# Three attention and mixing layers over split float32 matrix products

A Trainium2 kernel in raw Bass, and a series of changes to it. Each change is traced through the code, then its result is given.

SP streams weight subs into four `RAW` slots; ACT rounds each into `WH`, DVE forms the remainder `WL`, and PE multiplies the high and low parts against high and low activations into two `GP` blocks of PSUM. After each sub PE, ACT and DVE may each run a tick of attention work. PE writes logits to the two `LOG` banks, DVE adds bias and takes maxima, ACT exponentiates, and PE transposes through `PT` and accumulates in `OP`. DVE then scales the result, which returns through `PT` to `TF` and is split into `GH` and `GL`. Counting semaphores order the engines, `step` orders DVE against itself, and the norms pass from PE sums to a DVE variance, an ACT root and a DVE Newton step.

## The inputs

The reference program's inputs, by name, type and shape:

~~~text
x: float32 [1, 256, 2048]
rel_bias: float32 [32, 32]
even_norm: float32 [1, 2048]
even_w_in: float32 [1, 2048, 5328]
even_pool_w: float32 [1, 4, 256, 256]
even_pool_scale: float32 [1, 1024]
even_q_gain: float32 [1, 64]
even_k_gain: float32 [1, 64]
even_w_out: float32 [1, 2048, 2048]
odd_norm: float32 [1, 2048]
odd_w_in: float32 [1, 2048, 4608]
odd_q_gain: float32 [1, 64]
odd_k_gain: float32 [1, 64]
odd_sinks: float32 [1, 32]
odd_w_out: float32 [1, 2048, 2048]
norm_mix_g_2: float32 [1, 2048]
w_in_2: float32 [1, 2048, 14336]
gate_b_2: float32 [1, 6144]
rel_table_2: float32 [32, 8]
w_attn_o_2: float32 [1, 1024, 2048]
lru_conv_w_2: float32 [1, 4, 1024]
lru_conv_b_2: float32 [1, 1024]
lru_wa_2: float32 [1, 8, 128, 128]
lru_ba_2: float32 [1, 1024]
lru_wx_2: float32 [1, 8, 128, 128]
lru_bx_2: float32 [1, 1024]
lru_lambda_2: float32 [1, 1024]
w_lru_o_2: float32 [1, 1024, 2048]
sc_conv_w_2: float32 [1, 3, 1024]
w_sc_o_2: float32 [1, 1024, 2048]
w_out_2: float32 [1, 2048, 2048]
norm_mlp_g_2: float32 [1, 2048]
w_mlp_up_2: float32 [1, 2048, 8192]
w_mlp_down_2: float32 [1, 8192, 2048]
final_g_2: float32 [2048]
~~~

## The kernel

This version passes the check below. Parts that the changes do not touch are left out, as marked.

~~~python
import math
from contextlib import ExitStack, contextmanager
import numpy as np
import concourse.bass as bass
from concourse import mybir
F32 = mybir.dt.float32
F32R = mybir.dt.float32r
ALU = mybir.AluOpType
ACT = mybir.ActivationFunctionType
AX_X = mybir.AxisListType.X
P = 128
T = 256
D = 2048
NT = D // P
HALF = NT // 2
UNIT = HALF * T
EPS = 1e-6
NEG = -1.0e30
SUB = 1024
AHEAD = 4
BLK = 4 * P
DSA_HEADS, SWA_HEADS, MOBA_HEADS = 16, 32, 8
HD = 64
MHD = 128
TOPK = 64
TAKEN = -3.0e38
FUTURE = -1.0e38
ROWS = 384
LN1P_TERMS = 11
POOL_WINDOWS = (2, 4, 8, 16)
# ... lines 31 to 34 left out
MIX_BLOCKS = L3_BLOCKS + 48
OUT_BLOCKS = MIX_BLOCKS + 8
# ... lines 37 to 40 left out
L2_SUMS = (10, 20, 34, 52)
L2_VAR = (11, 21, 35, 52)
L2_ROOT = (11, 21, 35, 53)
L2_START = (13, 27, 41, 55)
L3_CONV, L3_GATES, L3_LRU, L3_SC = 28, 48, 59, 48
L1_OUT_TILES = (8, 9, 10, 11, 0, 1, 2, 3, 4, 5, 6, 7, 12, 13, 14, 15)
SMALL = {}
N_SMALL = 0
for _name, _n in (("g_even", NT), ("g_odd", NT), ("g_mix", NT), ("g_mlp", NT), ("g_final", NT),
                  ("pool_scale", HALF), ("dsa_q", 1), ("dsa_k", 1), ("swa_q", 1), ("swa_k", 1),
                  ("gate_b", 3 * NT), ("conv_w", 4 * HALF), ("conv_b", HALF), ("ba", HALF),
                  ("bx", HALF), ("lam", HALF), ("sc_w", 3 * HALF), ("sinks", SWA_HEADS)):
    SMALL[_name] = N_SMALL
    N_SMALL += _n
class Count:
    def __init__(self, sem):
        self.sem, self.base, self.i, self.step = sem, 0, None, 0
    @property
    def value(self):
        return self.base if self.i is None else self.i * self.step + self.base
    def add(self, n=1):
        self.base += n
        return self.value
# ... lines 64 to 73 left out
class Attention:
    def __init__(self, heads, hd, row0, at):
        self.heads, self.hd, self.row0, self.at = heads, hd, row0, at
        self.per = 512 // (4 * hd)
        self.units = [(g * self.per + c, qt, c == self.per - 1)
                      for g in range(heads // 4 // self.per) for qt in (1, 0) for c in range(self.per)]
    def banks(self, u):
        return [[0, 2], [1, 3]]
    def packs(self, u):
        blocks = [(h, kt) for h in range(4) for kt in range(self.units[u][1] + 1)]
        return [blocks[k:k + 4] for k in range(0, len(blocks), 4)]
    def n_banks(self, u):
        return sum(len(self.banks(v)) for v in range(u))
    def n_packs(self, u):
        return sum(len(self.packs(v)) for v in range(u))
    def n_flushes(self, u):
        return sum(last for *_, last in self.units[:u])
    def due(self, tick):
        return [(u, tick - at, (tick - at - 7 - self.units[u][1]) if self.units[u][2] else None)
                for u, at in enumerate(self.at) if 0 <= tick - at <= 13]
    def gate_at(self, u):
        return 2 if u == len(self.units) - 1 or self.hd == MHD else 4 if (self.heads, u) == (SWA_HEADS, 9) else 3
def index_banks(qt):
    n = 4 // (qt + 1)
    return [[h0 + 2 * m + odd for m in range(n)] for h0 in range(0, DSA_HEADS, 2 * n) for odd in range(2)]
DSA = Attention(DSA_HEADS, HD, 0, [L1_ATTEND + 2 + n for n in (0, 4, 7, 10, 14, 18, 21, 24)])
SWA = Attention(SWA_HEADS, HD, DSA_HEADS,
                [start + n for start in L2_START for n in ((0, 4, 7, 10) if start < L2_START[3] else (0, 3, 6, 9))])
MOBA = Attention(MOBA_HEADS, MHD, DSA_HEADS + SWA_HEADS, [5, 12, 19, 26])
BEFORE = {}
_u = _b = _p = _f = 0
for _a in (DSA, SWA, MOBA):
    BEFORE[_a] = (_u, _b, _p, _f)
    _n = len(_a.units)
    _u, _b, _p, _f = _u + _n, _b + _a.n_banks(_n), _p + _a.n_packs(_n), _f + _a.n_flushes(_n)
def build(nc, x_in, w_in, small_in_dram, tables_in, onehot_in, const_in, out):
    n_subs = w_in.shape[0]
    bias_rows = nc.dram_tensor("bias_rows", [DSA_HEADS + SWA_HEADS + MOBA_HEADS, ROWS], F32, kind="Internal")
    place = [-(-nc.sbuf_base // 64) * 64]
    def fixed(name, shape, dt=F32):
        t = nc.alloc_sbuf_tensor_at(name, shape, dt, offset=place[0])
        place[0] += -(-4 * int(np.prod(shape[1:])) // 32) * 32
        assert place[0] <= nc.sbuf_usable_end, (name, place[0])
        return t
    def view(name, shape, offset, dt=F32):
        return nc.alloc_sbuf_tensor_at(name, shape, dt, offset=offset)
    with ExitStack() as ctx:
        def sem(name):
            return ctx.enter_context(nc.semaphore(name))
        X = fixed("X", [P, NT, T])
        RAW = fixed("RAW", [P, AHEAD, SUB])
        WH = fixed("WH", [P, AHEAD, SUB], F32R)
        WL = fixed("WL", [P, AHEAD, SUB], F32R)
        H2 = fixed("H2", [P, NT, 2, T], F32R)
        HH, HL = H2[:, :, 0, :], H2[:, :, 1, :]
        g_at = place[0]
        G2 = fixed("G2", [P, NT, 2, T], F32R)
        GH, GL = G2[:, :, 0, :], G2[:, :, 1, :]
        s_at = place[0]
        S = fixed("S", [P, 8 * HALF, T])
# ... lines 134 to 138 left out
        SQACC = fixed("SQACC", [P, 2, T])
        LO = fixed("LO", [P, 2, T])
        pts_at = place[0]
        pts = fixed("pts", [P, 2, 512])
        TF = fixed("TF", [P, 512])
# ... lines 144 to 153 left out
        def unit(k):
            return s_at + 4 * UNIT * k
        def gunit(k):
            return g_at + 4 * UNIT * k
        def col(name, k=0, n=1):
            a = SMALL[name] + k
            return small[:, a:a + n]
        TABS = view("TABS", [33, 96], unit(7) + 4 * 3 * ROWS)
        SQTMP = view("SQTMP", [P, 2, T], pts_at)
        ONEHOT = view("ONEHOT", [33, 3, ROWS], unit(6))
        ROWS_SB = view("ROWS_SB", [32, 3, ROWS], unit(7))
        EA, EB, KT1, IKT = S[:, 40, :], S[:, 41, :], S[:, 42, :], S[:, 43, :]
        V1 = view("V1", [P, 2, P], unit(5) + 16 * T)
        IW = view("IW", [P, 2, P], unit(5) + 20 * T)
        SCORE = view("SCORE", [P, 384], unit(5) + 24 * T)
        TOP8 = view("TOP8", [P, 2, 8], unit(5) + 30 * T)
        INV = view("INV", [P, 4, 16], unit(5) + 30 * T + 64)
        RELU = view("RELU", [P, 2, 512], gunit(0))
# ... lines 172 to 174 left out
        WINDOW = [view(f"WINDOW{k}", [P, HALF, T], gunit(k)) for k in range(2)]
# ... lines 176 to 184 left out
        SCH, SCL = SC2[:, :, 0, :], SC2[:, :, 1, :]
        XC2 = view("XC2", [P, HALF, 2, T], gunit(2), F32R)
        XCH, XCL = XC2[:, :, 0, :], XC2[:, :, 1, :]
        LRU_I = view("LRU_I", [P, HALF, T], gunit(2))
        LRU_A = view("LRU_A", [P, HALF, T], gunit(3))
        LRU_A2 = view("LRU_A2", [P, HALF, T], pts_at)
        LRU_M = S[:, 24:32, :]
        XC = S[:, 56:64, :]
        SP8 = view("SP8", [P, 8, HALF], rq_at)
        MIX = S[:, 0:16, :]
        SG = S[:, 16:18, :]
        MT = S[:, 20:22, :]
        YT = S[:, 22:24, :]
        UT = S[:, 0:2, :]
        UU = S[:, 4:6, :]
        LAST_SQ = S[:, 8:12, :]
        LBUF = {a: view(f"L{n}", [P, 2, 4, T], o) for n, (a, o) in
                enumerate(((DSA, unit(7)), (SWA, unit(5)), (MOBA, gunit(2))))}
        BBUF = {a: view(f"B{n}", [P, 2, 4, T], o) for n, (a, o) in
                enumerate(((DSA, unit(6)), (SWA, unit(6)), (MOBA, unit(7))))}
        GP = ctx.enter_context(nc.psum_tensor("GP", [P, 2, 4, T], F32))
        LOG = ctx.enter_context(nc.psum_tensor("LOG", [P, 2, 512], F32))
        PT = ctx.enter_context(nc.psum_tensor("PT", [P, 4, P], F32))
        OP = ctx.enter_context(nc.psum_tensor("OP", [P, 512], F32))
        def gate_sums(gate, n):
            if gate == 0:
                return LOG[:, n // 2, (n % 2) * T:(n % 2 + 1) * T]
            return OP[:, (n % 2) * T:(n % 2 + 1) * T] if n >= 2 else PT[:, 2 * n:2 * n + 2, :].rearrange("p b q -> p (b q)")
        def halves_of(block):
            return GP[:, block % 2].rearrange("p (n h) t -> p n h t", h=2)
# ... lines 215 to 250 left out
        def _(sp):
            for k in range(AHEAD):
                sp.dma_start(RAW[:, k, :], w_in[k]).then_inc(raw_full[k], 16)
            with sp.Fori(1, n_subs // AHEAD) as i:
                for k in range(AHEAD):
                    sp.wait_ge(lo_ready, AHEAD * i + (k + 1 - AHEAD))
                    sp.dma_start(RAW[:, k, :], w_in[AHEAD * i + k]).then_inc(raw_full[k], 16)
            for n in range(4):
                sp.wait_ge(out_ready, n + 1)
# ... lines 260 to 262 left out
        def _(pe):
            sub, blk = Count(subs_used), Count(psum_free)
            pt_free = [None]
            def three(o, wh, wl, r2, start, stop):
                pe.matmul(o, wh, r2[:, 0, :], start=start, stop=False, skip_group_check=True)
                pe.matmul(o, wh, r2[:, 1, :], start=False, stop=False, skip_group_check=True)
                return pe.matmul(o, wl, r2[:, 0, :], start=False, stop=stop, skip_group_check=True)
            def two(o, wh, wl, r2, start, stop):
                if stop:
                    pe.matmul(o[:, 1, :], wl, r2[:, 0, :], start=False, stop=False, skip_group_check=True)
                    return pe.matmul(o, wh, r2, start=False, stop=True, skip_group_check=True)
                pe.matmul(o, wh, r2, start=start, stop=False, skip_group_check=True)
                return pe.matmul(o[:, 1, :], wl, r2[:, 0, :], start=False, stop=False, skip_group_check=True)
            def take_sub():
                pe.wait_ge(lo_ready, sub.value + 1)
                return sub.base % AHEAD
            def open_block():
                if blk.base >= 2:
                    pe.wait_ge(psum_free, blk.value - 1)
                blk.add()
                return blk.base - 1
            def gemm(R2, nkt=NT, k0=0, ready=None, tiles=None, tick=None):
                ps = halves_of(open_block())
                for j in range(nkt // 4):
                    if ready is not None:
                        done, before, step = ready
                        pe.wait_ge(done, before + step * (j + 1))
                    slot = take_sub()
                    wh = WH[:, slot].rearrange("p (k n) -> p k n", k=4)
                    wl = WL[:, slot].rearrange("p (k n) -> p k n", k=4)
                    for k in range(4):
                        kt = 4 * j + k
                        if tiles is not None:
                            pe.wait_ge(hl_ready, tiles + kt + 1)
                        for n in range(2):
                            c = slice(n * P, (n + 1) * P)
                            mm = two(ps[:, n], wh[:, k, c], wl[:, k, c], R2[:, k0 + kt],
                                     start=(kt == 0), stop=(kt == nkt - 1))
                    mm.then_inc(subs_used, 1)
                    sub.add()
                    if tick:
                        tick(j)
            def gemm_pair(R2, tiles, waits, tick):
                halves, n = [], 0
                for b, pairs in ((0, range(6)), (1, range(6)), (0, (6, 7)), (1, (6, 7))):
                    if pairs[0] == 0:
                        halves.append(GP[:, open_block() % 2])
                    for j in pairs:
                        if b == 0 and j % 2 == 0:
                            pe.wait_ge(gl_ready, waits[j // 2])
                        slot = take_sub()
                        wh = WH[:, slot].rearrange("p (k n) -> p k n", k=2)
                        wl = WL[:, slot].rearrange("p (k n) -> p k n", k=2)
                        for k in range(2):
                            kt = tiles[2 * j + k]
                            for m in range(4):
                                c = slice(m * P, (m + 1) * P)
                                mm = three(halves[b][:, m], wh[:, k, c], wl[:, k, c], R2[:, kt],
                                           start=(j == 0 and k == 0 and m % 2 == 0), stop=(j == 7 and k == 1))
                        mm.then_inc(subs_used, 1)
                        sub.add()
                        tick(n)
                        n += 1
            def gemms(n, R2):
                with loop(pe, n, [(sub, 4 * AHEAD), (blk, 4)]):
                    for _ in range(4):
                        gemm(R2)
            def ssq(n):
                pe.wait_ge(sq_ready, n + 1)
                pe.matmul(OP[:, 0:T], ones[:, :], SQACC[:, 0, :], start=True, stop=False)
                pe.matmul(OP[:, 0:T], ones[:, :], SQACC[:, 1, :], start=False, stop=True)\
                  .then_inc(ssq_done, 1)
            def transposes(src, wait, done, free):
                pe.wait_ge(*wait)
                if pt_free[0]:
                    pe.wait_ge(*pt_free[0])
                for b, ap in enumerate(src):
                    mm = pe.transpose(PT[:, b, :], ap, ident[:, :])
                mm.then_inc(done, 1)
                pt_free[0] = free
            def attend(a, tick, q_of, k_of, v_of):
                u0, bank0, pk0, f0 = BEFORE[a]
                L = LBUF[a]
                for u, d, flush in reversed(a.due(tick)):
                    chunk, qt, _ = a.units[u]
                    nk, packs = P * (qt + 1), a.packs(u)
                    bank, pk, fl = bank0 + a.n_banks(u), pk0 + a.n_packs(u), f0 + a.n_flushes(u)
                    if d == 0:
                        for heads in a.banks(u):
                            if bank >= 2:
                                pe.wait_ge(log_free, bank - 1)
                            for m, h in enumerate(heads):
                                mm = pe.matmul(LOG[:, bank % 2, m * nk:(m + 1) * nk],
                                               q_of(4 * chunk + h, qt), k_of(4 * chunk + h, nk),
                                               start=True, stop=True, skip_group_check=True)
                            mm.then_inc(log_ready, 1)
                            bank += 1
                    if d - 5 in range(len(packs)):
                        k = d - 5
                        transposes([L[:, u % 2, h, kt * P:(kt + 1) * P] for h, kt in packs[k]],
                                   (p_ready, u0 + u + 1), pt_ready, (pt_taken, pk + k + 1))
                    if d - 6 in range(len(packs)):
                        k = d - 6
                        pe.wait_ge(pt_taken, pk + k + 1)
                        if k == 0 and chunk % a.per == 0 and fl:
                            pe.wait_ge(o_ready, fl)
                        for b, (h, kt) in enumerate(packs[k]):
                            c = (4 * (chunk % a.per) + h) * a.hd
                            mm = pe.matmul(OP[:, c:c + a.hd], pts[:, (pk + k) % 2, b * P:(b + 1) * P],
                                           v_of(4 * chunk + h, kt), start=(c == 0 and kt == 0),
                                           stop=(kt == qt), skip_group_check=True)
                        mm.then_inc(pv_done, 1)
                    if flush == 1:
                        transposes([o_sb[:, b * P:(b + 1) * P] for b in range(4)],
                                   (o_ready, fl + 1), ot_ready, (ot_taken, fl + 1))
            def bias_tables():
                pe.wait_ge(consts_in, 16 * 4)
                pe.wait_ge(psum_free, 1)
                for k, o in enumerate((LOG[0:32, 0, 0:ROWS], LOG[0:32, 1, 0:ROWS], OP[0:32, 0:ROWS])):
                    mm = pe.matmul(o, TABS[0:33, 32 * k:32 * k + 32], ONEHOT[0:33, k, :], start=True, stop=True)
                mm.then_inc(rows_done, 1)
            gemm(H2, tiles=0)
            pe.wait_ge(consts_set, 1)
            ssq(0)
            def half_rows(tile_of):
                return lambda h, qt: S[HD * (h % 2):HD * (h % 2) + HD, tile_of(h), qt * P:(qt + 1) * P]
            def index(n):
                if n == 0:
                    pe.wait_ge(psum_free, 5)
                if n >= 2:
                    pe.wait_ge(idx_free, n - 1)
                qt, heads = [(qt, heads) for qt in (1, 0) for heads in index_banks(qt)][n]
                nk = P * (qt + 1)
                for m, h in enumerate(heads):
                    r = slice(HD * (h % 2), HD * (h % 2) + HD)
                    mm = pe.matmul(LOG[:, n % 2, m * nk:(m + 1) * nk],
                                   S[r, h // 2, qt * P:(qt + 1) * P], IKT[r, 0:nk],
                                   start=True, stop=True, skip_group_check=True)
                mm.then_inc(idx_ready, 1)
            def tick1(n):
                if n == 2:
                    bias_tables()
                if n == 3:
                    transposes([(EA, EB)[b // 2][:, (b % 2) * P:(b % 2 + 1) * P] for b in range(4)],
                               (psum_free, 1), once["va_transposed"], (once["va_taken"], 1))
                if n == 5:
                    pe.wait_ge(once["ksq1"], 1)
                    pe.wait_ge(rows_copied, 1)
                    pe.matmul(LOG[:, 0, 0:T], ones[0:HD, :], KSQ1[0:HD, :], start=True, stop=True)\
                      .then_inc(once["ksq1_summed"], 1)
                if n - L1_INDEX - 1 in range(12):
                    index(n - L1_INDEX - 1)
                if n == L1_QUERIES + 2:
                    pe.wait_ge(once["q1_squared"], 1)
                    pe.wait_ge(idx_free, 12)
                    for qt in range(2):
                        for t in range(HALF):
                            c = DSA_HEADS * qt + 2 * t
                            mm = pe.matmul(LOG[:, 1, c:c + 2], SQ1[:, t, qt * P:(qt + 1) * P], pair[:, :],
                                           start=True, stop=True, skip_group_check=True)
                    mm.then_inc(once["q1_summed"], 1)
                if n == DSA.at[0]:
                    pe.wait_ge(once["dsa_operands"], 1)
                attend(DSA, n, half_rows(lambda h: HALF + h // 2),
                       lambda h, nk: KT1[HD * (h % 2):HD * (h % 2) + HD, 0:nk],
                       lambda h, kt: V1[:, kt, HD:2 * HD])
            for b in range(20):
                gemm(H2, tick=lambda j: tick1(4 * b + j))
            for half in range(2):
# ... lines 432 to 436 left out
                for g in range(2):
                    for k in range(2):
                        for n in range(2):
                            c = slice(n * P, (n + 1) * P)
                            kt = 4 * half + 2 * g + k
                            mm = three(ps[:, 2 * g + n], wh[:, g, k, c], wl[:, g, k, c], G2[:, kt],
                                       start=(k == 0 and n == 0), stop=(k == 1))
                mm.then_inc(subs_used, 1)
                sub.add()
                tick1(L1_POOL + half)
# ... lines 447 to 451 left out
            def tick2(n):
# ... lines 453 to 455 left out
                if n == 4:
                    pe.wait_ge(once["ksq2"], 1)
                    pe.wait_ge(log_free, BEFORE[SWA][1])
                    for a in range(2):
                        r = slice(HD * a, HD * a + HD)
                        mm = pe.matmul(LOG[r, 0, :].rearrange("p (a t) -> p a t", a=2), ones[r, 0:HD],
                                       KSQ2[r, :, :], start=True, stop=True, skip_group_check=True)
                    mm.then_inc(once["ksq2_summed"], 1)
                if n in L2_START:
                    pe.wait_ge(kv_head_ready, L2_START.index(n) + 1)
# ... lines 466 to 468 left out
                if n in L2_SUMS:
                    j = L2_SUMS.index(n)
                    pe.wait_ge(q2_squared, j + 1)
                    pe.wait_ge(*pt_free[0])
                    for qt in range(2):
                        for t in range(4):
                            c = 8 * qt + 2 * t
                            mm = pe.matmul(PT[:, 0, c:c + 2], SQ2[:, t, qt * P:(qt + 1) * P], pair[:, :],
                                           start=True, stop=True, skip_group_check=True)
                    mm.then_inc(q2_summed, 1)
                    pt_free[0] = (q2_taken, j + 1)
            for b in range(16):
                gemm(H2, tick=lambda j: tick2(4 * b + j))
            gemm_pair(G2, range(NT), (8, 10, 12, 14), lambda n: tick2(64 + n))
            gemms(1, G2)
# ... lines 484 to 496 left out
            def lru_gates(half):
                if half == 0:
                    pe.wait_ge(once["xc_lo"], 1)
                    pe.wait_ge(log_free, BEFORE[MOBA][1] + MOBA.n_banks(4))
                    pe.wait_ge(*pt_free[0])
                else:
# ... lines 503 to 539 left out
            for k in range(6):
# ... lines 541 to 543 left out
                mm = pe.matmul(OP[:, 0:T], ones[:, :], src, start=(k == 0), stop=(k == 5))
            mm.then_inc(ssq_done, 1)
        @block.scalar
        def _(act):
# ... lines 548 to 551 left out
            def splits(n, tick=None):
                for j in range(n):
                    slot = sub.base % AHEAD
                    act.wait_ge(raw_full[slot], raw[slot].add(16))
                    if sub.i is not None or sub.base >= AHEAD:
                        act.wait_ge(subs_used, sub.value - (AHEAD - 1))
                    act.activation(WH[:, slot], RAW[:, slot], ACT.Copy).then_inc(hi_ready, 1)
                    sub.add()
                    if tick:
                        tick(j)
            def block_splits(tick=None, subs=4):
                splits(subs, tick)
                act.wait_ge(subs_used, used.add(subs))
                if blk.base:
                    act.wait_ge(psum_free, blk.value)
                blk.add()
                act.activation(LO[:, :, :], halves_of(blk.base - 1)[:, :, 1, :], ACT.Copy).then_inc(lo_taken, 1)
            def wide_splits(n, tick=None):
                splits(n, tick)
                used.add(n)
                blk.add()
            def root(src, dst):
                act.wait_ge(var_ready, var.add())
                act.activation(dst, src, ACT.Sqrt).then_inc(std_ready, 1)
            def token_root():
                root(TF[:, 0:T], TF[:, T:])
            def h_hi(gain, t0, n, ready):
                act.wait_ge(*ready)
                for k in range(n):
                    act.activation(HH[:, bass.ds(t0 + k, 1), :], X[:, bass.ds(t0 + k, 1), :], ACT.Copy,
                                   scale=small[:, bass.ds(t0 + (SMALL[gain] + k), 1)]).then_inc(hh_ready, 1)
# ... lines 583 to 600 left out
            def residual_blocks(gain):
                with loop(act, 2, rounds) as i:
                    for b in range(4):
                        wide_splits(4)
                        h_hi(gain, 8 * i + 2 * b, 2, (psum_free, blk.value))
            def attend(a, tick):
                u0, _, pk0, f0 = BEFORE[a]
                L = LBUF[a]
                due = [(u, d, flush, a.units[u][0], a.units[u][1], f0 + a.n_flushes(u))
                       for u, d, flush in a.due(tick)]
                for u, d, flush, chunk, qt, fl in due:
                    if d - 5 in range(len(a.packs(u))):
                        k = pk0 + a.n_packs(u) + d - 5
                        act.wait_ge(pt_ready, k + 1)
                        if k >= 2:
                            act.wait_ge(pv_done, k - 1)
                        act.activation(pts[:, k % 2, :].rearrange("p (b q) -> p b q", b=4), PT[:, :, :],
                                       ACT.Copy).then_inc(pt_taken, 1)
                    if flush == 1:
                        act.wait_ge(ot_ready, fl + 1)
                        act.activation(TF[:, :].rearrange("p (b q) -> p b q", b=4), PT[:, :, :],
                                       ACT.Copy).then_inc(ot_taken, 1)
                for u, d, flush, chunk, qt, fl in due:
                    if d == 3:
                        nk = P * (qt + 1)
                        act.wait_ge(max_ready, u0 + u + 1)
                        c = 4 * (chunk % a.per)
                        if a is SWA:
                            act.activation(sink_e[:, fl % 2, c:c + 4], sink_d[:, u % 4, :], ACT.Exp)
                        for h in range(4):
                            ins = act.activation(L[:, u % 2, h, 0:nk], L[:, u % 2, h, 0:nk], ACT.Exp,
                                                 bias=neg_max[:, u % 4, h:h + 1],
                                                 accum_out=sums[:, fl % 2, c + h:c + h + 1])
                        ins.then_inc(p_ready, 1)
                for u, d, flush, chunk, qt, fl in due:
                    if flush == a.gate_at(u):
                        t0 = 4 * (a.n_flushes(u) // 2) + (HALF if a is DSA else 0)
                        act.wait_ge(ot_taken if a is MOBA else gated, fl + 1)
                        act.activation(GH[:, t0:t0 + 4, qt * P:(qt + 1) * P],
                                       TF[:, :].rearrange("p (b q) -> p b q", b=4), ACT.Copy).then_inc(gh_ready, 1)
            act.dma_start(small[:, :], small_in_dram).then_inc(small_in, 16)
            for n in range(4):
# ... lines 643 to 649 left out
            for n in range(4):
                t = slice(4 * n, 4 * n + 4)
                h_hi("g_even", 4 * n, 4, (x_in_sem[n], 16))
                splits(1)
                act.activation(S[:, 16 + 4 * n:20 + 4 * n, :], X[:, t, :], ACT.Square).then_inc(sq0_ready, 1)
            block_splits()
            token_root()
            def tick1(n):
                if n == 2:
                    act.wait_ge(psum_free, 1)
                    act.activation(KSQ1[0:HD, :], EA[0:HD, :], ACT.Square).then_inc(once["ksq1"], 1)
                if n == 6:
                    root(TF[:, 0:T], TF[:, T:])
                if n - L1_INDEX - 1 in range(12):
                    k = n - L1_INDEX - 1
                    act.wait_ge(idx_ready, k + 1)
                    if k >= 2:
                        act.wait_ge(relu_used, k - 1)
                    act.activation(RELU[:, k % 2, :], LOG[:, k % 2, :], ACT.Relu).then_inc(idx_free, 1)
                if n == L1_QUERIES:
                    act.wait_ge(psum_free, 9)
                    act.activation(SQ1[:, :, :], S[:, HALF:2 * HALF, :], ACT.Square).then_inc(once["q1_squared"], 1)
                if n == L1_QUERIES + 4:
                    root(TF[:, 0:32], TF[:, T:T + 32])
                attend(DSA, n)
                if n in L1_SILU:
                    half = L1_SILU.index(n)
                    act.wait_ge(psum_free, 15 + 2 * half)
                    g = S[:, 16 + 4 * half:20 + 4 * half, :]
                    act.activation(g, g, ACT.Silu).then_inc(silu1, 1)
                if n == L1_POOL - 5:
                    act.wait_ge(once["pooled"], 1)
                    act.activation(GH[:, 0:8, :], S[:, 0:8, :], ACT.Copy).then_inc(once["pooled_hi"], 1)
                if n in (L1_POOL - 8, L1_POOL):
                    half = n // L1_POOL
                    act.wait_ge(psum_free, L1_PROJ - 2 + 2 * half)
                    g = S[:, 32 + 4 * half:36 + 4 * half, :]
                    act.activation(g, g, ACT.Silu).then_inc(once["silu_pool"], 1)
# ... lines 688 to 734 left out
            def sc_hi(half):
                act.wait_ge(once[f"sc_ready{half}"], 1)
                t = slice(4 * half, 4 * half + 4)
                act.activation(SCH[:, t, :], S[:, 16 + 4 * half:20 + 4 * half, :], ACT.Copy)\
                   .then_inc(once[f"sc_hi{half}"], 1)
# ... lines 740 to 808 left out
            def hidden_hi(t0):
                act.wait_ge(psum_free, blk.value)
                act.activation(GH[:, bass.ds(t0, 2), :], UT, ACT.Square)
                act.activation(UU, UT, ACT.Square).then_inc(gh_ready, 1)
# ... lines 813 to 835 left out
        def _(dve):
# ... lines 837 to 841 left out
            def splits(n, tick=None):
                for j in range(n):
                    slot = sub.base % AHEAD
                    dve.wait_ge(hi_ready, sub.value + 1)
                    dve.tensor_tensor(WL[:, slot], RAW[:, slot], WH[:, slot].bitcast(F32), ALU.subtract)\
                       .then_inc(lo_ready, 1)
                    sub.add()
                    if tick:
                        tick(j)
            def step(ins):
                ins.then_inc(dve_step, 1)
                dve.wait_ge(dve_step, steps_n.add())
            def block_done(n):
                dve.wait_ge(subs_used, used.add(n))
                blk.add()
                return GP[:, (blk.base - 1) % 2]
            def whole(dst, n=4):
                used.add(n)
                dve.wait_ge(lo_taken, lo.add())
                blk.add()
                return dve.tensor_tensor(dst, halves_of(blk.base - 1)[:, :, 0, :], LO[:, :, :], ALU.add)
            def rs_of(n):
                return rs[:, None, :].to_broadcast([P, n, T])
            def times_rs(dst):
                step(whole(dst))
                dve.tensor_tensor(dst, dst, rs_of(2), ALU.mult).then_inc(psum_free, 1)
            def variance(src, n, var, ready):
                dve.wait_ge(*ready)
                return dve.tensor_scalar(var, src, 1.0 / n, EPS, ALU.mult, ALU.add).then_inc(var_ready, 1)
            def rsqrt_of(var, tmp, y):
                dve.wait_ge(std_ready, std.add())
                step(dve.reciprocal(y, tmp))
                step(dve.tensor_tensor(tmp, y, y, ALU.mult))
                step(dve.tensor_tensor(tmp, tmp, var, ALU.mult))
                step(dve.tensor_scalar(tmp, tmp, -0.5, 1.5, ALU.mult, ALU.add))
                step(dve.tensor_tensor(y, y, tmp, ALU.mult))
            def rsqrt(src, n, var, tmp, y, ready):
                variance(src, n, var, ready)
                rsqrt_of(var, tmp, y)
            def token_norm(n):
                rsqrt(OP[:, 0:T], D, TF[:, 0:T], TF[:, T:], rs[:, :], (ssq_done, n + 1))
            def h_lo(gain, t0, n):
                for k in range(n):
                    s = bass.ds(t0 + k, 1)
                    dve.wait_ge(hh_ready, hh.add())
                    dve.scalar_tensor_tensor(out=HL[:, s, :], in0=X[:, s, :],
                                             scalar=small[:, bass.ds(t0 + (SMALL[gain] + k), 1)],
                                             in1=HH[:, s, :].bitcast(F32), op0=ALU.mult, op1=ALU.subtract)\
                       .then_inc(hl_ready, 1)
            def g_lo(dst, src, hi):
                dve.wait_ge(gh_ready, gh.add())
                dve.tensor_tensor(dst, src, hi.bitcast(F32), ALU.subtract).then_inc(gl_ready, 1)
            def add_wide_residual(t0, subs):
                ps = block_done(subs)
# ... lines 896 to 899 left out
            def add_residual(t0):
                block_done(4)
                ps, s = halves_of(blk.base - 1), bass.ds(t0, 2)
                step(dve.tensor_tensor(X[:, s, :], ps[:, :, 0, :], X[:, s, :], ALU.add))
                dve.tensor_tensor(X[:, s, :], ps[:, :, 1, :], X[:, s, :], ALU.add).then_inc(psum_free, 1)
            def paired_residual_blocks(gain, tick):
                splits(14, tick)
# ... lines 907 to 929 left out
            def attend(a, tick, scale, gate=None, mask=None):
                u0, bank0, pk0, f0 = BEFORE[a]
                L, B = LBUF[a], BBUF[a]
                tf = TF[:, :].rearrange("p (b q) -> p b q", b=4)
                due = [(u, d, flush, a.units[u][0], a.units[u][1], f0 + a.n_flushes(u))
                       for u, d, flush in a.due(tick)]
                for u, d, flush, chunk, qt, fl in due:
                    if flush == a.gate_at(u) + 1:
                        t0 = 4 * (a.n_flushes(u) // 2) + (HALF if a is DSA else 0)
                        q = slice(qt * P, (qt + 1) * P)
                        g_lo(GL[:, t0:t0 + 4, q], tf, GH[:, t0:t0 + 4, q])
                for u, d, flush, chunk, qt, fl in due:
                    if flush == 0:
                        n = 4 * a.per
# ... lines 944 to 949 left out
                        if fl:
                            dve.wait_ge(ot_ready, fl)
                        dve.tensor_tensor(o_sb[:, :].rearrange("p (h d) -> p h d", h=n),
                                          OP[:, :].rearrange("p (h d) -> p h d", h=n),
                                          r_sums[:, 0:n, None].to_broadcast([P, n, a.hd]), ALU.mult)\
                           .then_inc(o_ready, 1)
                for u, d, flush, chunk, qt, fl in due:
                    if d == 1:
                        bank = bank0 + a.n_banks(u)
                        nk, gc = P * (qt + 1), a.row0 // 4 + chunk
                        if qt:
                            dve.wait_ge(bias_in[gc % 2], 16 * (gc // 2 + 1))
                        if u >= 2:
                            dve.wait_ge(pt_ready, pk0 + a.n_packs(u - 1))
                        for heads in a.banks(u):
                            dve.wait_ge(log_ready, bank + 1)
                            for m, h in enumerate(heads):
                                ins = dve.scalar_tensor_tensor(
                                    out=L[:, u % 2, h, 0:nk], in0=LOG[:, bank % 2, m * nk:(m + 1) * nk],
                                    scalar=scale(4 * chunk + h, qt), in1=B[:, gc % 2, h, nk - 1::-1],
                                    op0=ALU.mult, op1=ALU.add)
                            ins.then_inc(log_free, 1)
                            bank += 1
                        dve.wait_ge(log_free, bank)
                        if mask is not None:
                            step(dve.tensor_tensor(L[:, u % 2, :, 0:nk], L[:, u % 2, :, 0:nk],
# ... lines 976 to 979 left out
                            step(ins)
                            sink = col("sinks", 4 * chunk, 4)
                            step(dve.scalar_tensor_tensor(out=nm, in0=sink, scalar=-1.0, in1=nm,
                                                          op0=ALU.mult, op1=ALU.min))
                            ins = dve.tensor_tensor(sink_d[:, u % 4, :], sink, nm, ALU.add)
                        ins.then_inc(max_ready, 1)
                for u, d, flush, chunk, qt, fl in due:
                    if gate is not None and flush == a.gate_at(u):
                        g = a.n_flushes(u) // 2
                        dve.wait_ge(gate, g + 1)
                        dve.wait_ge(ot_taken, fl + 1)
                        dve.tensor_tensor(tf, tf, S[:, 16 + 4 * g:20 + 4 * g, qt * P:(qt + 1) * P], ALU.mult)\
                           .then_inc(gated, 1)
            for n in range(4):
                h_lo("g_even", 4 * n, 4)
                splits(1)
            dve.wait_ge(sq0_ready, 4)
            for k in (16, 24):
                step(dve.tensor_tensor(S[:, k:k + 4, :], S[:, k:k + 4, :], S[:, k + 4:k + 8, :], ALU.add))
            step(dve.tensor_tensor(S[:, 16:20, :], S[:, 16:20, :], S[:, 24:28, :], ALU.add))
            dve.tensor_tensor(SQACC[:, :, :], S[:, 16:18, :], S[:, 18:20, :], ALU.add).then_inc(sq_ready, 1)
            dve.wait_ge(small_in, 16)
            dve.tensor_tensor(gg[:, 0:1], col("dsa_q"), col("dsa_k"), ALU.mult)
            step(dve.tensor_tensor(gg[:, 1:2], col("swa_q"), col("swa_k"), ALU.mult))
            splits(4)
            token_norm(0)
            step(whole(S[:, 40:42, :]))
            step(dve.tensor_tensor(S[:, 40:42, :], S[:, 40:42, :], rs_of(2), ALU.mult))
            for a in range(2):
                ins = dve.tensor_copy(IKT[HD * a:HD * a + HD, :], EB[0:HD, :])
            ins.then_inc(psum_free, 1)
            def scores(n):
                qt, heads = [(qt, heads) for qt in (1, 0) for heads in index_banks(qt)][n]
                nk, at = P * (qt + 1), 0 if qt else T
                score = SCORE[:, at:at + nk]
                dve.wait_ge(idx_free, n + 1)
                for m, h in enumerate(heads):
                    w = IW[:, qt, HD + h:HD + h + 1]
# ... lines 1018 to 1024 left out
            def tick1(n):
                if n == 3:
                    dve.wait_ge(rows_done, 1)
                    dve.tensor_copy(ROWS_SB[:, 0:2, :], LOG[0:32, :, 0:ROWS])
                    dve.tensor_copy(ROWS_SB[:, 2, :], OP[0:32, 0:ROWS]).then_inc(rows_copied, 1)
                if n == 4:
                    dve.wait_ge(once["va_transposed"], 1)
                    dve.tensor_copy(V1[:, :, :], PT[:, 0:2, :])
                    dve.tensor_scalar(IW[:, :, :], PT[:, 2:4, :], DSA_HEADS ** -0.5 * HD ** -0.5, None, ALU.mult)\
                       .then_inc(once["va_taken"], 1)
                if n == 6:
                    rsqrt(LOG[:, 0, 0:T], HD, TF[:, 0:T], TF[:, T:], RK1[:, :], (once["ksq1_summed"], 1))
                    for a in range(2):
                        ins = dve.scalar_tensor_tensor(out=KT1[HD * a:HD * a + HD, :], in0=EA[0:HD, :],
                                                       scalar=gg[0:HD, 0:1], in1=RK1[0:HD, :], op0=ALU.mult,
                                                       op1=ALU.mult)
                    step(ins)
                    dve.wait_ge(once["va_taken"], 1)
                if n - L1_INDEX - 2 in range(12):
                    scores(n - L1_INDEX - 2)
                if n == L1_INDEX + 14:
                    dve.sem_inc(score_ready, 1)
                if n == L1_QUERIES + 4:
                    rsqrt(LOG[:, 1, 0:32], HD, TF[:, 0:32], TF[:, T:T + 32], rq[:, 0:32], (once["q1_summed"], 1))
                    step(dve.tensor_scalar(rq[:, 0:32], rq[:, 0:32], HD ** -0.5, None, ALU.mult))
                if n - L1_QUERIES in range(TOPK // 4):
                    if n == L1_QUERIES:
                        dve.wait_ge(score_causal, 1)
                    qt = n % 2
                    score = SCORE[:, T * (1 - qt):T * (1 - qt) + P * (qt + 1)]
                    step(dve.max(TOP8[:, qt, :], score))
                    step(dve.match_replace(score, TOP8[:, qt, :], score, TAKEN))
                if n == L1_ATTEND:
                    step(dve.tensor_scalar(SCORE[:, :], SCORE[:, :], 0.5 * (TAKEN + FUTURE), NEG, ALU.is_gt,
                                           ALU.mult))
                    dve.sem_inc(once["dsa_operands"], 1)
                attend(DSA, n, lambda h, qt: rq[:, 16 * qt + h:16 * qt + h + 1], gate=silu1,
                       mask=lambda qt: SCORE[:, 0:T] if qt else SCORE[:, T:])
                if n == L1_POOL - 4:
                    dve.wait_ge(once["pooled_hi"], 1)
                    dve.tensor_tensor(GL[:, 0:8, :], S[:, 0:8, :], GH[:, 0:8, :].bitcast(F32), ALU.subtract)\
                       .then_inc(once["pooled_lo"], 1)
# ... lines 1067 to 1143 left out
            def short_conv(t):
                step(dve.tensor_tensor(S[:, 40 + t, :], S[:, 40 + t, :], S[:, 48 + t, :], ALU.mult))
                taps(S[:, 48 + t, :], S[:, 40 + t, :], t, "sc_w", 3)
            def sc_product(half):
                sb, conv = S[:, 16 + 4 * half:20 + 4 * half, :], S[:, 48 + 4 * half:52 + 4 * half, :]
                dve.wait_ge(psum_free, L3_BLOCKS - 2 + 2 * half)
                dve.tensor_tensor(sb, sb, conv, ALU.mult)\
                   .then_inc(once[f"sc_ready{half}"], 1)
# ... lines 1152 to 1286 left out
            def step(ins):
                ins.then_inc(pool_step, 1)
                pool.wait_ge(pool_step, steps_n.add())
# ... lines 1290 to 1351 left out
def buckets(max_distance):
    n = np.arange(T)
    large = 16 + (np.log(np.maximum(n, 1).astype(np.float32) / np.float32(16))
                  / np.float32(math.log(max_distance / 16)) * np.float32(16)).astype(np.int32)
    return np.where(n < 16, n, np.minimum(large, 31))
# ... lines 1357 to 1378 left out
def paired(subs):
    order = [*range(6), *range(8, 14), 6, 7, 14, 15]
    return subs[order]
# ... lines 1382 to 1411 left out
def tiles(v):
    return np.asarray(v, np.float32).reshape(-1, P).T
def kernel(**a):
# ... lines 1415 to 1417 left out
    twice = lambda v: np.tile(np.asarray(v, np.float32).reshape(HD, 1), (2, 1))
# ... lines 1419 to 1435 left out
    ins = [nc.dram_tensor(n, v.shape, F32, kind="ExternalInput").ap() for n, v in arrays.items()]
    out = nc.dram_tensor("y_dram", [P, NT, T], F32, kind="ExternalOutput").ap()
# ... lines 1438 to 1442 left out
~~~

## The check

Each version is built for the chip and then run in the instruction-level simulator with its race detector on. The run must end, and the outputs must be finite and agree with the reference within bounds. A version can fail by a data race (a PSUM bank conflict among them), a semaphore race, a deadlock, NaN or inf, wrong values, a read of memory that it has not written, or a refusal by the build. The simulator fills memory that was never written with NaN and refuses most reads of bytes that still belong to an earlier tile.

## Change 1, to the kernel above

~~~diff
--- before.py
+++ after.py
@@ -954,6 +954,13 @@
                                           r_sums[:, 0:n, None].to_broadcast([P, n, a.hd]), ALU.mult)\
                            .then_inc(o_ready, 1)
                 for u, d, flush, chunk, qt, fl in due:
+                    if gate is not None and flush == a.gate_at(u):
+                        g = a.n_flushes(u) // 2
+                        dve.wait_ge(gate, g + 1)
+                        dve.wait_ge(ot_taken, fl + 1)
+                        dve.tensor_tensor(tf, tf, S[:, 16 + 4 * g:20 + 4 * g, qt * P:(qt + 1) * P], ALU.mult)\
+                           .then_inc(gated, 1)
+                for u, d, flush, chunk, qt, fl in due:
                     if d == 1:
                         bank = bank0 + a.n_banks(u)
                         nk, gc = P * (qt + 1), a.row0 // 4 + chunk
@@ -983,25 +990,21 @@
                                                           op0=ALU.mult, op1=ALU.min))
                             ins = dve.tensor_tensor(sink_d[:, u % 4, :], sink, nm, ALU.add)
                         ins.then_inc(max_ready, 1)
-                for u, d, flush, chunk, qt, fl in due:
-                    if gate is not None and flush == a.gate_at(u):
-                        g = a.n_flushes(u) // 2
-                        dve.wait_ge(gate, g + 1)
-                        dve.wait_ge(ot_taken, fl + 1)
-                        dve.tensor_tensor(tf, tf, S[:, 16 + 4 * g:20 + 4 * g, qt * P:(qt + 1) * P], ALU.mult)\
-                           .then_inc(gated, 1)
             for n in range(4):
                 h_lo("g_even", 4 * n, 4)
                 splits(1)
-            dve.wait_ge(sq0_ready, 4)
             for k in (16, 24):
+                dve.wait_ge(sq0_ready, 2 * (k // 8) - 2)
                 step(dve.tensor_tensor(S[:, k:k + 4, :], S[:, k:k + 4, :], S[:, k + 4:k + 8, :], ALU.add))
+                if k == 16:
+                    splits(1)
             step(dve.tensor_tensor(S[:, 16:20, :], S[:, 16:20, :], S[:, 24:28, :], ALU.add))
             dve.tensor_tensor(SQACC[:, :, :], S[:, 16:18, :], S[:, 18:20, :], ALU.add).then_inc(sq_ready, 1)
+            splits(1)
             dve.wait_ge(small_in, 16)
             dve.tensor_tensor(gg[:, 0:1], col("dsa_q"), col("dsa_k"), ALU.mult)
             step(dve.tensor_tensor(gg[:, 1:2], col("swa_q"), col("swa_k"), ALU.mult))
-            splits(4)
+            splits(2)
             token_norm(0)
             step(whole(S[:, 40:42, :]))
             step(dve.tensor_tensor(S[:, 40:42, :], S[:, 40:42, :], rs_of(2), ALU.mult))
~~~

The change moves the DVE product that gates `TF` ahead of the logits step in `attend`, and interleaves the start-up `splits` calls with the sums over squares. Two things are to be checked: whether the waits on `gate` and `ot_taken` can be met before that tick's logits step runs, and whether each `sq0_ready` count covers all the squares its sum reads.

ACT adds `ot_taken` at `flush == 1`, while the product runs at `flush == a.gate_at(u)`, which is 2, 3 or 4, so that copy lies at least one tick back. The logits step supplies `log_free` and `max_ready`. ACT first waits for that `max_ready` at `d == 3`, two ticks after `d == 1`. PE needs that `log_free` at the next unit's `d == 0`, and starts are at least 3 ticks apart. DSA's gate `silu1` comes from an ACT step that waits for `psum_free` 15 or 17, to which the logits step adds nothing. SWA's gate is in lines left out, and it could depend on the logits step only through those two counts. Both waits are met without it.

Square `n` fills `S[:, 16 + 4 * n:20 + 4 * n, :]` and adds one. For `k` 16 the wait is 2 and covers tiles 16 to 23; for `k` 24 it is 4 and covers 24 to 31.

The splits still total 4 + 1 + 1 + 2 = 8. Splits five to eight need `hi_ready` 5 to 8. ACT gives these after its four squares, once `subs_used` is 1 to 4. PE reaches that with `lo_ready` 4 and `hl_ready` 16, all from the first DVE loop, so no circle forms.

Verdict: it passes the check.

Result: the version passed the check.

## Change 2, to the kernel above

~~~diff
--- before.py
+++ after.py
@@ -267,12 +267,14 @@
                 pe.matmul(o, wh, r2[:, 0, :], start=start, stop=False, skip_group_check=True)
                 pe.matmul(o, wh, r2[:, 1, :], start=False, stop=False, skip_group_check=True)
                 return pe.matmul(o, wl, r2[:, 0, :], start=False, stop=stop, skip_group_check=True)
-            def two(o, wh, wl, r2, start, stop):
-                if stop:
-                    pe.matmul(o[:, 1, :], wl, r2[:, 0, :], start=False, stop=False, skip_group_check=True)
-                    return pe.matmul(o, wh, r2, start=False, stop=True, skip_group_check=True)
-                pe.matmul(o, wh, r2, start=start, stop=False, skip_group_check=True)
-                return pe.matmul(o[:, 1, :], wl, r2[:, 0, :], start=False, stop=False, skip_group_check=True)
+            def take_high():
+                pe.wait_ge(hi_ready, sub.value + 1)
+                return sub.base % AHEAD
+            def by_halves(o, w, r, start, stop):
+                for m in range(2):
+                    c = slice(HD * m, HD * m + HD)
+                    mm = pe.matmul(o[c], w[:, c], r, start=start, stop=stop, skip_group_check=True)
+                return mm
             def take_sub():
                 pe.wait_ge(lo_ready, sub.value + 1)
                 return sub.base % AHEAD
@@ -287,17 +289,20 @@
                     if ready is not None:
                         done, before, step = ready
                         pe.wait_ge(done, before + step * (j + 1))
-                    slot = take_sub()
+                    slot = take_high()
                     wh = WH[:, slot].rearrange("p (k n) -> p k n", k=4)
                     wl = WL[:, slot].rearrange("p (k n) -> p k n", k=4)
                     for k in range(4):
-                        kt = 4 * j + k
                         if tiles is not None:
-                            pe.wait_ge(hl_ready, tiles + kt + 1)
+                            pe.wait_ge(hl_ready, tiles + 4 * j + k + 1)
                         for n in range(2):
-                            c = slice(n * P, (n + 1) * P)
-                            mm = two(ps[:, n], wh[:, k, c], wl[:, k, c], R2[:, k0 + kt],
-                                     start=(kt == 0), stop=(kt == nkt - 1))
+                            pe.matmul(ps[:, n], wh[:, k, n * P:(n + 1) * P], R2[:, k0 + 4 * j + k],
+                                      start=(j == 0 and k == 0), stop=False, skip_group_check=True)
+                    take_sub()
+                    for k in range(4):
+                        for n in range(2):
+                            mm = pe.matmul(ps[:, n, 1, :], wl[:, k, n * P:(n + 1) * P], R2[:, k0 + 4 * j + k, 0, :],
+                                           start=False, stop=(4 * j + k == nkt - 1), skip_group_check=True)
                     mm.then_inc(subs_used, 1)
                     sub.add()
                     if tick:
@@ -348,15 +353,16 @@
                     nk, packs = P * (qt + 1), a.packs(u)
                     bank, pk, fl = bank0 + a.n_banks(u), pk0 + a.n_packs(u), f0 + a.n_flushes(u)
                     if d == 0:
-                        for heads in a.banks(u):
-                            if bank >= 2:
-                                pe.wait_ge(log_free, bank - 1)
-                            for m, h in enumerate(heads):
-                                mm = pe.matmul(LOG[:, bank % 2, m * nk:(m + 1) * nk],
-                                               q_of(4 * chunk + h, qt), k_of(4 * chunk + h, nk),
-                                               start=True, stop=True, skip_group_check=True)
-                            mm.then_inc(log_ready, 1)
-                            bank += 1
+                        if bank >= 2:
+                            pe.wait_ge(log_free, bank)
+                        turns = [(m, b) for m in range(2) for b in range(2)]
+                        for m, b in turns if a.hd == HD else sorted(turns, key=lambda t: t[1]):
+                            h = a.banks(u)[b][m]
+                            mm = pe.matmul(LOG[:, (bank + b) % 2, m * nk:(m + 1) * nk],
+                                           q_of(4 * chunk + h, qt), k_of(4 * chunk + h, nk),
+                                           start=True, stop=True, skip_group_check=True)
+                            if m == 1:
+                                mm.then_inc(log_ready, 1)
                     if d - 5 in range(len(packs)):
                         k = d - 5
                         transposes([L[:, u % 2, h, kt * P:(kt + 1) * P] for h, kt in packs[k]],
~~~

In `gemm`, a sub's `WH` matmuls now run after `hi_ready` and its `WL` matmuls after `lo_ready`, and `attend` fills both `LOG` banks behind one wait. Two things are to be checked: whether every `WH` and `WL` read in `gemm` follows the write of that slot, and whether the wait for `log_free` to reach `bank` covers both `LOG` banks and can be met.

ACT adds `hi_ready` once per `WH` slot written and DVE adds `lo_ready` once per `WL` slot. `take_high` waits for `sub.value + 1` ahead of the first `k` loop, and `take_sub` waits for the same number of `lo_ready` ahead of the second. ACT overwrites a slot for sub s only at `subs_used` s - 3, and DVE's write follows that `hi_ready`. The last `WL` matmul adds `subs_used`, and the Trainium skill's TensorE page says matmuls complete in program order, so the slot's `WH` reads are finished too. Each `hl_ready` wait precedes both uses of its tile of `R2`. Reads follow writes in every slot.

DVE adds `log_free` once per bank read. Every unit takes two banks, so `bank` is even on entry, and a count of `bank` says that the previous unit's two banks, both halves of `LOG`, were read. DVE reads them at that unit's `d == 1`, and unit starts are at least 3 ticks apart, so the count arrives. Each `log_ready` add sits on `m == 1`, after its bank's `m == 0`.

Verdict: it passes the check.

Result: the version passed the check.

## Change 3, to the kernel above

~~~diff
--- before.py
+++ after.py
@@ -572,7 +572,7 @@
                 blk.add()
             def root(src, dst):
                 act.wait_ge(var_ready, var.add())
-                act.activation(dst, src, ACT.Sqrt).then_inc(std_ready, 1)
+                act.activation(dst, src, ACT.Abs_reciprocal_sqrt).then_inc(std_ready, 1)
             def token_root():
                 root(TF[:, 0:T], TF[:, T:])
             def h_hi(gain, t0, n, ready):
@@ -870,7 +870,7 @@
                 return dve.tensor_scalar(var, src, 1.0 / n, EPS, ALU.mult, ALU.add).then_inc(var_ready, 1)
             def rsqrt_of(var, tmp, y):
                 dve.wait_ge(std_ready, std.add())
-                step(dve.reciprocal(y, tmp))
+                pass
                 step(dve.tensor_tensor(tmp, y, y, ALU.mult))
                 step(dve.tensor_tensor(tmp, tmp, var, ALU.mult))
                 step(dve.tensor_scalar(tmp, tmp, -0.5, 1.5, ALU.mult, ALU.add))
~~~

The change makes `root` apply `Abs_reciprocal_sqrt` in place of `Sqrt`, and replaces the `reciprocal` step in `rsqrt_of` with `pass`. Two things are to be checked: whether every other reader of `root`'s output takes it as an inverse root, and whether `y` holds the inverse-root estimate when the first Newton step in `rsqrt_of` reads it.

`root` writes its `dst` and adds `std_ready`: `TF[:, T:]` in `token_root` and at tick 6, `TF[:, T:T + 32]` at `L1_QUERIES + 4`. The printed code waits for `std_ready` only in `rsqrt_of`, and each of those calls receives the same region as `tmp`. So `tmp` now carries the inverse root of `var`, and no printed reader takes it for a plain root. The first place gives no fault.

The line that carried `tmp` into `y` is now `pass`. The next instruction is `step(dve.tensor_tensor(tmp, y, y, ALU.mult))`, which reads `y` twice and writes its product over `tmp`. The only write of `y` left is the last step, three instructions later.

The first call is `token_norm(0)`, with `rs[:, :]` as `y`. Before it the printed DVE lines write `HL`, `WL`, tiles of `S`, `SQACC` and `gg`, but nothing in `rs`. That first Newton instruction therefore reads `rs` unwritten. A chip would take whatever bytes lay there, and the good estimate in `tmp` is destroyed by the same instruction.

Verdict: it reads memory that it has not written, or goes out of bounds.

Result: the version read memory that it had not written, or went out of bounds.

~~~text
RuntimeError: Attempt to read data for sbuf tensor rs_60 (id: 17) accessed memory that's uninitialized
~~~

## Change 4, to the kernel above

~~~diff
--- before.py
+++ after.py
@@ -44,6 +44,8 @@
 L2_START = (13, 27, 41, 55)
 L3_CONV, L3_GATES, L3_LRU, L3_SC = 28, 48, 59, 48
 L1_OUT_TILES = (8, 9, 10, 11, 0, 1, 2, 3, 4, 5, 6, 7, 12, 13, 14, 15)
+LAST = ((0, 4), (4, 4), (8, 4), (12, 2), (14, 2))
+WARM = 24
 SMALL = {}
 N_SMALL = 0
 for _name, _n in (("g_even", NT), ("g_odd", NT), ("g_mix", NT), ("g_mlp", NT), ("g_final", NT),
@@ -89,10 +91,13 @@
     def n_flushes(self, u):
         return sum(last for *_, last in self.units[:u])
     def due(self, tick):
-        return [(u, tick - at, (tick - at - 7 - self.units[u][1]) if self.units[u][2] else None)
+        return [(u, tick - at, (tick - at - 6 - self.units[u][1]) if self.units[u][2] else None)
                 for u, at in enumerate(self.at) if 0 <= tick - at <= 13]
     def gate_at(self, u):
-        return 2 if u == len(self.units) - 1 or self.hd == MHD else 4 if (self.heads, u) == (SWA_HEADS, 9) else 3
+        return {(SWA_HEADS, 5): 4, (SWA_HEADS, 9): 5}.get((self.heads, u), 3)
+    def high_at(self, u):
+        last = u == len(self.units) - 1
+        return self.gate_at(u) + (0 if last or (self.heads, u) in ((SWA_HEADS, 5), (SWA_HEADS, 9)) else 1)
 def index_banks(qt):
     n = 4 // (qt + 1)
     return [[h0 + 2 * m + odd for m in range(n)] for h0 in range(0, DSA_HEADS, 2 * n) for odd in range(2)]
@@ -100,6 +105,7 @@
 SWA = Attention(SWA_HEADS, HD, DSA_HEADS,
                 [start + n for start in L2_START for n in ((0, 4, 7, 10) if start < L2_START[3] else (0, 3, 6, 9))])
 MOBA = Attention(MOBA_HEADS, MHD, DSA_HEADS + SWA_HEADS, [5, 12, 19, 26])
+FLUSHED = (1, 2, 3, 6) + tuple(range(7, 19))
 BEFORE = {}
 _u = _b = _p = _f = 0
 for _a in (DSA, SWA, MOBA):
~~~

The change starts each flush one tick earlier in `due`, sets new `gate_at` ticks, and defines `high_at`, `FLUSHED`, `LAST` and `WARM`. Two things are to be checked: whether `pv_done` can reach a unit's last pack in the tick where flush is 0, and whether the `flush == 1` copy into `TF` follows every earlier use of `TF` by `root`, `rsqrt_of` and `g_lo`.

With the new `due`, flush is 0 at `d` = 6 + `qt`. A unit has 4(`qt` + 1) blocks, hence `qt` + 1 packs, and PE issues the last one's product at `d - 6` = `qt`. That is the same tick, and its `pt_taken` comes from ACT's copy one tick back. `pv_done` can arrive.

DSA unit 1 has `qt` 1 and starts at `L1_ATTEND` + 6, so its flush 1 falls at `L1_ATTEND` + 14. Unit 2 has `qt` 0 and starts at `L1_ATTEND` + 9, so its only pack, at `d` 5, falls in the same tick. Units 0 and 1 own four packs, so this one's copy adds `pt_taken` 5.

PE walks `reversed(a.due(tick))`. It transposes unit 2's pack into `PT`, sets `pt_free[0]` to `pt_taken` 5, and must see that count before transposing `o_sb` and adding `ot_ready` 1. ACT walks upward: unit 1's `act.wait_ge(ot_ready, fl + 1)` asks for 1 and stands ahead of unit 2's copy. Each holds what the other needs. The `TF` copy is never issued, and both engines stop.

Verdict: it deadlocks.

Result: the version deadlocked.

~~~text
DeadlockException: Deadlock detected!
simulate(): machine quiescent with 45 timeline(s) still parked — deadlock:
  core 0 I-12783: parked on SemWait { wait: SyncWait { sync_type: semaphore, id: 147, ant_name: Some("ot_ready"), wait_mode: sem_ge_imm, wait_value: Some(1), wait_reg: None }, receive_overhead_ns: 8 }
  core 0 I-12785: parked on DeviceAcquire { device: Engine { engine: Activation, component: WAIT_STAGE }, role: OTHER, parts: DeviceParts { mask: 65535, mode: 0 } }
  core 0 I-1495: parked on DeviceAcquire { device: Engine { engine: PE, component: WAIT_STAGE }, role: OTHER, parts: DeviceParts { mask: 65535, mode: 0 } }
  core 0 I-1495: parked on SemWait { wait: SyncWait { sync_type: semaphore, id: 144, ant_name: Some("pt_taken"), wait_mode: sem_ge_imm, wait_value: Some(5), wait_reg: None }, receive_overhead_ns: 29 }
[cut]
~~~

## Change 5, to the kernel above

~~~diff
--- before.py
+++ after.py
@@ -390,15 +390,17 @@
                 if n == 0:
                     pe.wait_ge(psum_free, 5)
                 if n >= 2:
-                    pe.wait_ge(idx_free, n - 1)
-                qt, heads = [(qt, heads) for qt in (1, 0) for heads in index_banks(qt)][n]
+                    pe.wait_ge(idx_free, n)
+                qt, even = [(qt, heads) for qt in (1, 0) for heads in index_banks(qt)][n]
                 nk = P * (qt + 1)
-                for m, h in enumerate(heads):
-                    r = slice(HD * (h % 2), HD * (h % 2) + HD)
-                    mm = pe.matmul(LOG[:, n % 2, m * nk:(m + 1) * nk],
-                                   S[r, h // 2, qt * P:(qt + 1) * P], IKT[r, 0:nk],
-                                   start=True, stop=True, skip_group_check=True)
-                mm.then_inc(idx_ready, 1)
+                for m, h0 in enumerate(even):
+                    for b in range(2):
+                        h, r = h0 + b, slice(HD * b, HD * b + HD)
+                        mm = pe.matmul(LOG[:, b, m * nk:(m + 1) * nk],
+                                       S[r, h // 2, qt * P:(qt + 1) * P], IKT[r, 0:nk],
+                                       start=True, stop=True, skip_group_check=True)
+                        if m == len(even) - 1:
+                            mm.then_inc(idx_ready, 1)
             def tick1(n):
                 if n == 2:
                     bias_tables()
~~~

The change makes each call of `index` fill both `LOG` banks, taking heads `h0` and `h0 + 1` in turn, with two `idx_ready` increments and a wait for `idx_free` to reach `n`. Two things are to be checked: whether both `LOG` banks are free when a call writes them, and whether heads and `idx_ready` counts over all calls match what `scores` and ACT expect.

Call 0 takes the list [0, 2] with `nk` 256. It puts heads 0 and 2 in `LOG[:, 0]` and heads 1 and 3 in `LOG[:, 1]`, and adds `idx_ready` twice. ACT's first Relu waits for `idx_ready` 1 and reads `LOG[:, 0]`. Call 1, one tick later, skips its wait because of `if n >= 2`, and its first matmul writes `LOG[:, 0]` again.

Between the calls PE runs one sub and waits for `lo_ready` and, if a block opens there, for the `psum_free` of the block two back, whose `LO` copy ACT makes before this Relu. ACT has split eight subs before the blocks in which it ticks, whereas PE has used four, so that sub was split ahead of the Relu and `lo_ready` does not carry it. Nothing orders the read against call 1's write. The Trainium skill's PSUM page says the hardware does not arbitrate two engines in one bank and quadrant, so a chip is harmed too.

The second place is also broken. Twelve calls add `idx_ready` 24 times against ACT's 12 waits, and the list [1, 3] yields heads 2 and 4 for `b` 1. The race is met first, at call 1's opening matmul.

Verdict: it fails with a data race.

Result: the version failed with a data race.

~~~text
PsumBankConflict: PSUM bank conflict (core 0): Activation READ(LOG) and the earlier PE WRITE(LOG) both use PSUM bank 4, partitions 0-31, and nothing orders them: the earlier instruction is PE instruction #383 and engine Activation is only synchronized with PE instructions through #365. Two engines may not access one 2048-byte PSUM bank within the same 32-partition quadrant at the same time, reads included and whether or not their bytes overlap (here partitions 0-127 on PE and 0-127 on Activation): the bank is one single-ported RAM per partition and the hardware does not arbitrate. On trn2 the NEFF runs to completion and NRT reports TRAINIUM_NC_ERROR_TYPE_PSUM_COLLISION (NRT_EXEC_COMPLETED_WITH_ERR, code 1004), a colliding read can return corrupted data and a colliding Activation or DVE write is mostly dropped; measured for every pairing of a PE write, an Activation read or write and a DVE read or write in one block, clean across quadrants and across banks. Order the two with a semaphore wait, or put them on different banks. (neuron-cc's scheduler fences such pairs, in a pass concourse does not run; Tile serializes the accesses to each PSUM bank.)
[cut]
~~~
